# A change to a kernel

A Trainium2 kernel in raw Bass. Each change is traced through the code before it is run; then its result is given, and at the end why.

## The inputs

From the reference program:

~~~python
D_MODEL = 1024
BATCH = 1
SEQ = 256
DEPTH = 2
N_A = DEPTH // 2
N_B = DEPTH - N_A
CONV_WIDTH = 31
N_HEADS = 8
HEAD_DIM = 64
V_DIM = 2 * HEAD_DIM
QK_WIDTH = 2 * N_HEADS * HEAD_DIM
V_WIDTH = N_HEADS * V_DIM
N_BUCKETS = 32
MAX_DISTANCE = 128
Q_BLOCK = 128
N_EXPERTS = 16
N_GROUPS = 4
EXPERTS_PER_GROUP = N_EXPERTS // N_GROUPS
TOP_K = 2
D_EXPERT = 512
ALPHA = (2.0 * DEPTH) ** 0.25
BETA = (8.0 * DEPTH) ** -0.25
LN_EPS = 1e-5
DEPTH_2 = 1
ATTN_HEADS = 8
ATTN_KV_GROUPS = 2
IDX_HEADS = 4
IDX_DIM = 64
TOPK_MAX = 256
NUM_BUCKETS = 32
HGRN_HEADS = 4
HGRN_DIM = 128
HGRN_CHUNK = 64
CONV_W = 512
CONV_K = 3
D_FF = 4 * D_MODEL
ATTN_W = ATTN_HEADS * HEAD_DIM
KV_W = ATTN_KV_GROUPS * HEAD_DIM
HGRN_W = HGRN_HEADS * HGRN_DIM
N_BRANCH = 3
EPS = 1e-6
SPLITS = (ATTN_W, KV_W, KV_W,
          IDX_HEADS * IDX_DIM, IDX_DIM, IDX_HEADS,
          HGRN_W, HGRN_W, HGRN_W, HGRN_W,
          CONV_W, CONV_W, CONV_W,
          N_BRANCH * D_MODEL)
def setup_inputs(seed=0):
    out = dict(first_inputs(seed))
    for name, value in second_inputs(seed + 1).items():
        if name != "x":
            out[name + "_2"] = value
    return out
def setup_inputs(seed=0):
    import zlib
    import numpy as np
    out = dict(_drawn_inputs(seed))
    spreads = {}
    factors = {'b_subln_g': 2.743,
     'q_norm_g_2': 8.0,
     'k_norm_g_2': 8.0,
     'hgrn_norm_g_2': 8.0,
     'ln_mlp_g_2': 3.355}
    for name, (base, spread) in spreads.items():
        noise = np.random.default_rng([zlib.crc32(name.encode()), seed]).standard_normal(out[name].shape)
        drawn = base * np.exp(spread * noise) if base else spread * noise
        out[name] = __import__('jax').numpy.asarray(drawn.astype(out[name].dtype))
    for name, factor in factors.items():
        out[name] = (out[name] * factor).astype(out[name].dtype)
    return out
~~~

## The kernel

This version passes the check below. Parts that the changes do not touch are left out, as marked.

~~~python
from contextlib import ExitStack
import math
import concourse.bass as bass
from concourse import mybir
F32 = mybir.dt.float32
F32R = mybir.dt.float32r
I32 = mybir.dt.int32
ALU = mybir.AluOpType
ACT = mybir.ActivationFunctionType
AX = mybir.AxisListType.X
P = 128
D = 1024
T = 256
NT = T // P
KD = D // P
HALF = 512
RING = 3
BLK = 4096
# ... lines 19 to 34 left out
EXPERTS = 16
GROUPS = 4
PER_GROUP = EXPERTS // GROUPS
PAIRS = EXPERTS // 2
# ... lines 39 to 57 left out
BETWEEN = {0: ("hg",), 1: ("gates", 0), 2: ("gates", 1), 3: ("gates", 2), 4: ("gates", 3), 5: ("gates", 4),
# ... lines 59 to 68 left out
def program(nc, a, out):
    ctx = ExitStack()
    with ctx:
# ... lines 72 to 74 left out
        def sem(name):
            if name not in sems:
                sems[name] = ctx.enter_context(nc.semaphore(name))
            return sems[name]
# ... lines 79 to 81 left out
        xtok = sb("xtok", [P, NT, D])
# ... lines 83 to 93 left out
        ident = sb("ident", [P, P])
# ... lines 95 to 122 left out
        with nc.sbuf_tensor("wslots", [P, 2, BLK], F32) as wslots, nc.sbuf_tensor("moe_x", [P, 2, D], F32) as moe_x, \
                nc.sbuf_tensor("y_r", [P, 2, D], F32) as y_r:
            pass
        w_hi = [sb(f"w_hi{i}", [P, BLK // 2]) for i in range(2)]
        w_lo = [sb(f"w_lo{i}", [P, BLK // 2]) for i in range(2)]
        with nc.sbuf_tensor("x_rep", [P, 3, STACK, REACH], F32) as x_rep:
            pass
        x_hi = sb("x_hi", [P, KD, T])
        x_lo = sb("x_lo", [P, KD, T])
# ... lines 132 to 180 left out
        NG = NT * GROUPS
# ... lines 182 to 193 left out
        xg = [moe_x[:, i, :].rearrange("p (c n) -> p c n", c=KD) for i in range(2)] + [take(KD, P)]
# ... lines 195 to 255 left out
        mixed = res
# ... lines 257 to 270 left out
        sel = tiny(NG, PER_GROUP)
# ... lines 272 to 329 left out
        def bank(label):
            return banks[uses[label][0]]
        def claim(pe, label, i=0):
            if uses[label][1] or uses[label][2]:
                pe.wait_ge(bank_free[uses[label][0]], nth(label, i))
        def ready(eng, label, i=0):
            eng.wait_ge(bank_ready[uses[label][0]], nth(label, i) + 1)
        def freed(eng, label, i=0):
            eng.wait_ge(bank_free[uses[label][0]], nth(label, i) + 1)
        def full(ins, label):
            ins.then_inc(bank_ready[uses[label][0]], 1)
# ... lines 341 to 471 left out
        blocks, order = {}, []
        slot_due, held = [0] * len(slots), [None] * len(slots)
        dense_n = [0]
        def add(label, src, cols, read, per=0, slot=None):
# ... lines 476 to 520 left out
        for name, c0 in (("cc", C_CC), ("ch", C_CH), ("cb", C_CB)):
# ... lines 522 to 535 left out
        hi_made, lo_made, hi_read = ([sem(f"w_{what}{hb}") for hb in range(2)] for what in
                                     ("hi_made", "lo_made", "hi_read"))
        lo0_read = sem("w_lo0_read")
# ... lines 539 to 545 left out
        def nth_split(label, i=0):
# ... lines 547 to 559 left out
        def ring_half(label, hb):
            b = blocks[label]
            n = half_rows(label) * b["cols"]
            return slots[b["slot"]][:, hb * n:(hb + 1) * n]
        def part(which, label, hb):
            return which[hb][:, 0:half_rows(label) * blocks[label]["cols"]]
# ... lines 566 to 573 left out
        def low(eng, ops, label, hb, i=0, pieces=1):
            eng.wait_ge(hi_made[hb], nth_split(label, i) + 1)
            first, later = split_before[label]
            if hb == 0 and first is not None:
                eng.wait_ge(lo0_read, nth_split(label, i))
            elif first is not None:
                if isinstance(i, int) and i == 0:
                    multiplied(eng, *first)
                elif later is not None:
                    multiplied(eng, later, i - 1)
                else:
                    multiplied(eng, first[0], i)
            n = half_rows(label) * blocks[label]["cols"] // pieces
            for j in range(pieces):
                x = slice(j * n, (j + 1) * n)
                last = ops.tensor_tensor(part(w_lo, label, hb)[:, x].bitcast(F32R), ring_half(label, hb)[:, x],
                                         part(w_hi, label, hb)[:, x], ALU.subtract)
            last.then_inc(lo_made[hb], 1)
        def block(label):
            b = blocks[label]
            w = slots[b["slot"]][:, 0:BLK if b["cols"] != IKW else KD * IKW]
            return w.rearrange("p (k n) -> p k n", n=b["cols"])
        def landed(pe, label, i=0):
            b = blocks[label]
            pe.wait_ge(slot_landed[b["slot"]], b["due"] + 16 * b["per"] * i)
        def half_read(eng, label):
            kind, l, e = label
            eng.wait_ge(sem("half_read"), 2 * PAIRS * l + 2 * (e // 2) + ("gate", "up").index(kind) + 1)
        def was_read(eng, label, i=0):
            r = blocks[label]["read"]
            if label in splits:
                for hb in range(2):
                    eng.wait_ge(lo_made[hb], nth_split(label, i) + 1)
# ... lines 607 to 614 left out
        def over_pairs(eng, body, begin=None):
            with eng.Fori(0, ROUNDS - 1) as r:
                if begin is not None:
                    begin(r)
                with eng.Fori(0, PAIRS) as u:
                    body(r, u, r * PAIRS + u + 1)
# ... lines 621 to 628 left out
        def mirrored(x):
            first = x.offset + x.shape[-1] - 1
            return bass.AP(x.tensor, first, [list(d) for d in x.ap[:-1]] + [[-1, x.shape[-1]]])
        def unit_heads(u):
# ... lines 633 to 643 stand in the diff
                src = b["src"] if src is None else src
                if len(src.shape) == 4:
                    name, g = label
                    to = block(label).rearrange("p k (m n) -> p k m n", m=2)
                    for m, signal in enumerate((sem(f"{name}_half"), slot_landed[b["slot"]])):
                        sp.dma_start(to[:, :, m, :], src[:, :, m, :]).then_inc(signal, 16)
# ... lines 650 to 654 left out
            def stream(first, last):
                for label in order[first:last]:
                    slot_free(label)
                    load(label)
            def load_half(label, hb):
                b = blocks[label]
                n = BLK // b["cols"] // 2
                k = slice(hb * n, (hb + 1) * n)
                sp.dma_start(block(label)[:, k, :], b["src"][:, k, :]).then_inc(slot_landed[b["slot"]], 16)
            def experts(l):
                first = [(MOE_BLOCKS[n][0], l, MOE_BLOCKS[n][1]) for n in MOE_FIRST[l]]
                for label in first:
                    slot = blocks[label]["slot"]
                    if slot >= RING + 2:
# ... lines 669 to 678 left out
                        else:
                            for b in range(4):
                                ready(sp, ("oT", b))
# ... lines 682 to 722 left out
            def keep_gated(c, n, signal):
                sp.dma_start(gated.ap()[:, c:c + n, :], hpad[:, c:c + n, :]).then_inc(sem(signal), 16)
# ... lines 725 to 773 left out
        def _(pool):
            g = nc.gpsimd
            g.memset(ident[:], 0.0).then_inc(sem("c0"), 1)
            g.memset(ones[:], 1.0).then_inc(sem("c0"), 1)
# ... lines 778 to 781 left out
            pool.wait_ge(sem("c0"), 2)
            g.affine_select(out=ident[:], in_=ident[:], compare_op=ALU.not_equal, fill=1.0, base=0,
                            pattern=[[-1, P]], channel_multiplier=1).then_inc(sem("ident"), 1)
# ... lines 785 to 823 left out
            def load_row(at, src, l, signal):
                pool.dma_start(at, src[l:l + 1, :].broadcast_to([P, D])).then_inc(sem(signal), 16)
# ... lines 826 to 848 left out
            low(pool, g, FIRST_BEHIND[1], 0, pieces=4)
# ... lines 850 to 861 left out
            for label in ("hq", "hi", "cc", "ch", "cb", "hg", *[("gates", j) for j in range(6)]):
                for hb in range(2):
                    low(pool, g, label, hb, pieces=4)
            for label in (*[("branch", br) for br in BRANCHES], ("out", 0)):
                for hb in range(1 if label[0] == "branch" else 2):
                    low(pool, g, label, hb, pieces=4)
        @blk.scalar
        def _(act):
# ... lines 870 to 874 left out
            def copy(dst, src):
                return s.activation(dst, src, ACT.Copy)
            def scaled(dst, src, c, gain, shift):
                if gain is None:
                    return copy(dst, src)
                if gain == R_SUBG:
                    return s.activation(dst, src, ACT.Copy, scale=pcol[:, R_SUBG:R_SUBG + 1])
                if shift is None:
                    return s.activation(dst, src, ACT.Copy, scale=pcol[:, gain + c:gain + c + 1])
                return s.activation(dst, src, ACT.Identity, scale=pcol[:, gain + c:gain + c + 1],
                                    bias=pcol[:, shift + c:shift + c + 1])
            def router_tile(name, t, halves):
                for half in halves:
                    ready(act, (name, 2 * t + half))
                    free(copy(router_x(t)[:, 4 * half:4 * half + 4, :],
                              bank((name, 2 * t + half))[:].rearrange("p (c n) -> p c n", c=4)), (name, 2 * t + half))
            def permuted(name, t):
# ... lines 892 to 908 stand in the diff
                if splits[label] != (0, 0):
                    act.wait_ge(hi_read[hb], nth_split(label, i))
                copy(part(w_hi, label, hb).bitcast(F32R), ring_half(label, hb)).then_inc(hi_made[hb], 1)
            def highs(label, i=0):
                for hb in range(2):
                    high(label, hb, i)
# ... lines 915 to 918 left out
            def second_tile(n):
                at = int(n[2:]) // 2
                act.wait_ge(sem("res_whole"), at + 1)
                s.activation(xtok[:, 1, :], res[:, 1, :], ACT.Identity, accum_out=tile_sum).then_inc(sem("tile_sum"), 1)
# ... lines 923 to 926 left out
                s.activation(xtok[:, 1, :], res[:, 1, :], ACT.Square, scale=-1.0, bias=mv[:, 1, 0:1],
                             accum_out=mv[:, 1, 1:2]).then_inc(sem("ln_var"), 1)
                act.wait_ge(sem("ln_var"), NT * (int(n[2:]) + 1))
                s.activation(rstd[:, 1, 0:1], mv[:, 1, 1:2], ACT.Sqrt, scale=1.0 / D, bias=eps_ln[:]).then_inc(sem("ln_std"), 1)
            def std(n, eps, ts=range(NT)):
# ... lines 932 to 939 stand in the diff
                            (R_CW2, a["conv_w_2"][0])):
                src = chunks(src)
                par(params[r0:r0 + src.shape[0], 0, :], src, "par_rows")
            par(params[0:B1_ROWS, 1, :], chunks(a["a_b_pw1"]), "par_rows")
# ... lines 944 to 947 left out
            highs(("pw1", "g", 0))
            ready(act, "params")
            copy(pcol[:, 0:R_SUBG], bank("params")[:, 0:R_SUBG])
# ... lines 951 to 953 left out
            copy(wdw[:], bank("taps")[:, 0:CONV * KD])
            free(copy(wcol, bank("taps")[:, 2 * P:4 * P].rearrange("p (q c g) -> p q c g", q=STEPS, c=KD)), "taps")
            highs(("pw1", "a", 1))
            freed(act, "params")
            act.wait_ge(sem("ident"), 1)
            def gate(half, units):
                for n in units:
                    c = R_B1 + KD + 4 * half + n
                    from_ = ("pw1", "g", half, n // 2)
# ... lines 963 to 975 left out
            free(copy(line[0:2 * HEADS, :], mirrored(bank("line")[0:2 * HEADS, 0:BIAS_SPAN])), "line")
            freed(act, "line")
            act.dma_start(lines.ap()[:, 0:BIAS_SPAN], line[0:2 * HEADS, :]).then_inc(sem("lines"), 16)
            highs(("pw1", "g", 1))
            gate(1, (0, 1))
            high(("pw2", 0), 0)
            gate(1, (2, 3))
            high(("pw2", 0), 1)
# ... lines 984 to 998 left out
            for q in range(4):
# ... lines 1000 to 1005 left out
                copy(x_hi[:, c, :].bitcast(F32R), conv[:, c, :]).then_inc(sem("conv_hi"), 1)
            highs(("pw2", 1))
            def experts(l):
# ... lines 1009 to 1038 left out
                def over_copies(r, u, n):
# ... lines 1040 to 1052 left out
                    copy(hxT[:, 0, :, :], banks[7][:].rearrange("p (j n) -> p j n", j=4)).then_inc(sem(f"over_copies{l}"), 1)
# ... lines 1054 to 1071 left out
            second_tile("ln1")
# ... lines 1073 to 1109 left out
            def heads_high(b, dst, channels, ts):
                ready(act, ("oT", b))
                n = ts.stop - ts.start
                s.activation(dst[:, channels, ts].bitcast(F32R), bank(("oT", b))[:].rearrange("p (c t) -> p c t", t=n), ACT.Copy,
                             scale=pcol[:, R_SUBG:R_SUBG + 1]).then_inc(sem("x_hi"), 1)
# ... lines 1115 to 1282 left out
            for n in range(len(LEVELS) + 1):
# ... lines 1284 to 1288 left out
                for t in range(NT if n in BETWEEN else 0):
                    use_ = (*BETWEEN[n], t)
# ... lines 1291 to 1295 left out
                if n == len(LEVELS) - 1:
                    freed(act, ("yaT", 1))
                    copy(x_hi[:, 0:4, :].bitcast(F32R), yaT).then_inc(sem("ya_hi"), 1)
                if coming:
                    high(coming, 1)
                if n == 0:
                    ready(act, ("yaT", 0))
                    free(copy(yaT[:, 0:2, :], bank(("yaT", 0))[:].rearrange("p (c t) -> p c t", c=2)), ("yaT", 0))
            ready(act, "lev01")
            free(copy(att01, bank("lev01")[:].rearrange("p (h t) -> p h t", h=HH)), "lev01")
            act.wait_ge(sem("yc"), 1)
            copy(x_hi[:, 4:8, :].bitcast(F32R), ycT).then_inc(sem("yc_hi"), 1)
            for t in range(NT):
                if t == 0:
                    high(("branch", 2), 0)
# ... lines 1311 to 1313 left out
            high(("branch", 2), 1)
            high(("branch", 1), 0)
            for b in range(2):
                ready(act, ("yhT", b))
                copy(x_hi[:, 2 * b:2 * b + 2, :].bitcast(F32R), bank(("yhT", b))[:].rearrange("p (c t) -> p c t", c=2))\
                    .then_inc(sem("yh_hi"), 1)
            high(("branch", 1), 1)
            highs(("out", 0))
            high_T("mixed")
            highs(("out", 1))
            highs(("mu", 0), 0)
            mean_square("rm1", "mixed_in", (1, 2))
            high_T("rm1", R_MLP2)
            def mlp(i, following):
# ... lines 1328 to 1336 left out
                highs(("mu", 1), i)
                hidden_high(0)
                highs(("md", 0), i)
                hidden_high(1)
                highs(("md", 1), i)
                if following:
                    highs(("mu", 0), i + 1)
            with act.Fori(0, 3) as i:
# ... lines 1345 to 1364 stand in the diff
                for _ in range(times):
                    mm(bank(label)[:, 0:cols], ident[:], moving[:, 0:cols], start=True, stop=True)
            def split_product(label, units, w_moves, xh=x_hi, xl=x_lo, i=0, start=True, stop=True, between=None,
                              steps=None, arrives=None, order=None, heads=None):
                rows_, n_units = half_rows(label), len(units)
                order = order or [(hb, u) for hb in range(2) for u in range(n_units)]
                for at_, (hb, u) in enumerate(order):
# ... lines 1372 to 1375 left out
                    opening, closing = (hb not in [o[0] for o in some] for some in (order[:at_], order[at_ + 1:]))
                    if opening:
                        pe.wait_ge(hi_made[hb], nth_split(label, i) + 1)
                        if arrives is not None:
                            pe.wait_ge(sem("x_hi"), ROUNDED[arrives] + 2 * (hb + 1))
                    wide_ = dict(n=blocks[label]["cols"])
                    wh, wl = (part(w, label, hb).rearrange("p (k n) -> p k n", **wide_).bitcast(F32R) for w in (w_hi, w_lo))
                    use_, cols, xs, ws, *place = units[u]
                    at, opens, closes = place or (0, True, True)
                    if hb == 0 and start and opens:
                        claim(pe, use_, i)
                    for n, (x_, w_) in enumerate(((xh, wh), (xl, wh), (xh, wl))):
                        if heads is not None and (hb, u) in heads and n < 2:
                            b = heads[hb, u]
                            if n == 0:
                                pe.wait_ge(sem("x_hi"), ROUNDED["oT"] + b + 1)
                            else:
                                freed(pe, ("oT", b))
                        if n == 1 and opening and arrives is not None:
                            for b in (2 * hb, 2 * hb + 1):
                                freed(pe, (arrives, b))
                        if n == 2 and opening:
                            pe.wait_ge(lo_made[hb], nth_split(label, i) + 1)
                        for k in range(rows_):
                            xk = x_[:, hb * rows_ + k, xs].bitcast(F32R)
                            wk = w_[:, k, ws]
                            still, moving = (xk, wk) if w_moves else (wk, xk)
                            last = mm(bank(use_)[0:still.shape[1], at:at + cols], still, moving,
                                      start=start and opens and (hb, n, k) == (0, 0, 0),
                                      stop=stop and closes and (hb, n, k) == (1, 2, rows_ - 1))
                            if n == 2 and k == 0 and opening and closing:
                                last.then_inc(hi_read[hb], 1)
                        if n == 1 and closing and not opening:
                            last.then_inc(hi_read[hb], 1)
                    if hb == 0 and closing:
                        last.then_inc(lo0_read, 1)
                    if hb and not isinstance(blocks[label]["read"], str):
                        if closes:
                            full(last, use_)
                    elif hb and closing:
                        last.then_inc(sem(blocks[label]["read"]), 1)
            def linear_tok(name, label, cols=HALF, i=0, **more):
                whole = name if isinstance(name, tuple) else (name,)
                split_product(label, [((*whole, t), cols, slice(t * P, (t + 1) * P), slice(0, cols)) for t in range(NT)],
                              True, i=i, **more)
            def linear_T(name, label, n0=0, **more):
# ... lines 1422 to 1437 stand in the diff
                tr(bank("params")[:, 0:R_ROWS], params[0:R_ROWS, 0, :], ident[0:R_ROWS, 0:R_ROWS])
                full(tr(bank("params")[:, R_B1:R_SUBG + 1], params[0:B1_ROWS + 1, 1, :], ident[0:B1_ROWS + 1, 0:B1_ROWS + 1]),
                     "params")
                pe.wait_ge(sem("par_taps"), 16 * 2)
                claim(pe, "taps")
                for n in range(2):
                    tr(bank("taps")[:, n * 124:(n + 1) * 124], wst[0:124, n, :], ident[0:124, 0:124])
                pe.wait_ge(sem("par_stack"), 16 * STEPS)
                pe.wait_ge(sem("hpad0"), 3)
                for n in range(2):
                    last = tr(bank("taps")[:, (2 + n) * P:(3 + n) * P], wstack[:, n, :], ident[:])
                full(last, "taps")
            pw1("g", 0, between=parameters)
# ... lines 1451 to 1453 left out
            claim(pe, "line")
            full(mm(bank("line")[0:2 * HEADS, :], tables[:], onehot[0:33, :], start=True, stop=True), "line")
            pw1("a", 1)
            pw1("g", 1, order=[(hb, 2 * m + n) for m in range(2) for hb in range(2) for n in range(2)])
            def over_channels(name, still, src, channels, first=False, last_=False):
                for k in channels:
                    ins = mm(bank(name)[:, 0:T], still[:], src[:, k, :], start=first and k == channels[0],
                             stop=last_ and k == channels[-1])
                if last_:
                    full(ins, name)
            claim(pe, "conv_mean")
            for n, c in enumerate(PE_CHUNKS):
                claim(pe, ("tap", c))
                pe.wait_ge(sem("stacked"), n + 1)
                pe.wait_ge(sem(f"moved{c % 3}"), 16 * STACK * (2 if c > 4 else 1))
                for q in range(STEPS):
                    for g in range(STACK):
                        last = mm(bank(("tap", c))[g * STRIP:(g + 1) * STRIP, 0:T], stacked(c)[:, q, g, :],
                                  shifted_rows(c)[:, g, STACK * q:STACK * q + T], start=q == 0, stop=q == STEPS - 1)
                full(last, ("tap", c))
# ... lines 1474 to 1479 left out
            claim(pe, "conv_var")
            pe.wait_ge(sem("conv_added"), 2)
            over_channels("conv_var", mean_w, squares(0), (0, 1), first=True)
            claim(pe, "conv_rest")
# ... lines 1484 to 1509 left out
            def norm_T(name, src=res, made="xhat", before=0):
# ... lines 1511 to 1513 left out
                for t in range(NT):
                    pe.wait_ge(sem(f"{name}_{made}"), t + 1)
                    for b in range(4):
# ... lines 1517 to 1519 left out
                        if t == NT - 1:
                            full(last, (name, b))
            def experts(l):
                n = f"ln{2 * l}"
                claim(pe, ("router", l))
                pe.wait_ge(sem("par_router"), 48)
                for t in range(NT):
                    tile_T(n, t, res, "xhat")
                    for k in range(KD):
                        if k % 4 == 0:
                            freed(pe, (n, 2 * t + k // 4))
                        last = mm(bank(("router", l))[:, t * EXPERTS:(t + 1) * EXPERTS], router_x(t)[:, k, :],
                                  rw[:, k, :], start=k == 0, stop=k == KD - 1)
                full(last, ("router", l))
                warm(("rank", l), 2)
                pe.wait_ge(sem("chosen"), l + 1)
                r = bank(("rank", l))
                mm(r[:, 0:16], earlier[:], chosen[:, 0, :], start=True, stop=True)
                mm(r[:, 16:32], ones[:], chosen[:, 0, :], start=True, stop=False)
                full(mm(r[:, 16:32], earlier[:], chosen[:, 1, :], start=False, stop=True), ("rank", l))
                claim(pe, ("totals", l))
                for t in range(NT):
                    last = mm(bank(("totals", l))[:, 0:EXPERTS], ones[:], chosen[:, t, :], start=t == 0, stop=t == NT - 1)
                full(last, ("totals", l))
                def pick(b, sel, gates_u):
                    for t in range(NT):
                        tr(b[:, t * P:(t + 1) * P], sel[:, t, :], ident[:])
                    for t in range(NT):
                        last = mm(b[:, T:T + 2], sel[:, t, :], gates_u(t), start=t == 0, stop=t == NT - 1)
                    return last
                def gather(b, sel, chunks, at_=lambda n, t: None):
                    width = sel.shape[2]
                    for i, c in enumerate(chunks):
                        for n, rows_ in enumerate((tok_hi, tok_lo)):
                            for t in range(NT):
                                at_(n, t)
                                last = mm(b[:, i * width:(i + 1) * width], rows_[:, t, c * P:(c + 1) * P].bitcast(F32R),
                                          sel[:, t, :].bitcast(F32R), start=(n, t) == (0, 0), stop=(n, t) == (1, NT - 1))
                    return last
                def pair_product(b, k_range, still, moving, at_k=lambda k: None, half_at=None):
                    for k in range(k_range):
                        at_k(k)
                        for half in range(2):
                            last = mm(b[half * CAP:(half + 1) * CAP, :], still(k)[:, half * CAP:(half + 1) * CAP],
                                      moving(half, k), start=k == 0, stop=k == k_range - 1)
                        if k == half_at:
                            last.then_inc(sem("half_read"), 1)
# ... lines 1567 to 1579 stand in the diff
                            b = bank(("xg", l, 0, r))
                            if n == 0:
                                claim(pe, ("xg", l, 0, r))
                            else:
                                pe.wait_ge(sem("tok_lo"), 4 * l + 2 * (r // 2) + 2)
                            for i in range(2):
                                c = 2 * r + i
# ... lines 1587 to 1593 stand in the diff
                            if n:
                                full(last, ("xg", l, 0, r))
                def into(kind, u):
                    claim(pe, (kind, l, u))
                    for half in range(2):
                        landed(pe, (kind, l, 2 * u + half))
                    full(pair_product(bank((kind, l, u)), KD, lambda k: xg[u % 3][:, k, :],
                                      lambda half, k: block((kind, l, 2 * u + half))[:, k, :],
                                      lambda k: freed(pe, ("xg", l, u // 2, k // 2)) if k % 2 == 0 else None,
                                      half_at=KD // 2 - 1), (kind, l, u))
                def hidden_T(u):
                    claim(pe, ("hT", l, u))
                    freed(pe, ("up", l, u))
                    for j in range(4):
                        last = tr(bank(("hT", l, u))[:, j * P:(j + 1) * P], hx[:, 0, j * P:(j + 1) * P], ident[:])
                    full(last, ("hT", l, u))
                def down(u):
# ... lines 1611 to 1613 left out
                    for h in range(2):
                        claim(pe, ("y", l, u, h))
                        full(pair_product(bank(("y", l, u, h)), 4, lambda j: hxT[:, 0, j, :],
                                          lambda half, j: block(("down", l, 2 * u + half))[:, j, h * HALF:(h + 1) * HALF]),
                             ("y", l, u, h))
                def placed(b, buf, t, h):
                    for n, y in enumerate((y_hi, y_lo)):
                        last = mm(b, sel_T[:, buf, t * P:(t + 1) * P].bitcast(F32R),
                                  y[:, h * HALF:(h + 1) * HALF].bitcast(F32R), start=n == 0, stop=n == 1)
                    return last
                def scatter(u):
# ... lines 1625 to 1627 left out
                    for t in range(NT):
                        for h in range(2):
                            claim(pe, ("sc", l, u, t, h))
                            full(placed(bank(("sc", l, u, t, h))[:], u % 2, t, h), ("sc", l, u, t, h))
# ... lines 1632 to 1635 left out
                for u in range(PAIRS):
# ... lines 1637 to 1678 left out
                with pe.If(more > 0):
# ... lines 1680 to 1683 left out
                    pe.wait_ge(sem(f"over_steps{l}"), 4 * PAIRS * (ROUNDS - 1))
# ... lines 1685 to 1999 left out
            def branch(br, cs, steps=None, order=None):
                split_product(("branch", br), [(("branch", br, t, h), HALF, slice(t * P, (t + 1) * P), slice(h * HALF, (h + 1) * HALF))
                                               for t in range(NT) for h in range(2)], True, x_hi[:, cs, :], x_lo[:, cs, :],
                              steps=steps, order=order)
# ... lines 2004 to 2014 left out
            branch(1, slice(0, 4), order=[(hb, 2 * t + h) for t in range(NT) for hb in range(2) for h in range(2)])
            norm_T("mixed", mixed, "rows")
            linear_tok(("out", 0), ("out", 0), arrives="mixed")
            linear_tok(("out", 1), ("out", 1), order=[(hb, t) for t in range(NT) for hb in range(2)])
            norm_T("rm1", before=3)
            def mlp(i, first=False, last_=False, arrives=None):
# ... lines 2021 to 2023 left out
                hidden(0, arrives=arrives)
# ... lines 2025 to 2030 left out
            mlp(0, first=True, arrives="rm1")
# ... lines 2032 to 2035 left out
        def _(dve):
# ... lines 2037 to 2042 left out
            def lows(label, i=0):
                for hb in range(2):
                    low(dve, v, label, hb, i)
            def router_half(name):
# ... lines 2047 to 2054 stand in the diff
                    if gain is None:
                        last = v.tensor_tensor(x_lo[:, cs, :].bitcast(F32R),
                                               bank((name, b))[:].rearrange("p (c t) -> p c t", c=2), x_hi[:, cs, :],
                                               ALU.subtract)
                    else:
                        for c in (2 * b, 2 * b + 1):
                            g_ = gain if gain == R_SUBG else gain + c
                            last = v.scalar_tensor_tensor(x_lo[:, c, :].bitcast(F32R),
                                                          bank((name, b))[:, c % 2 * T:c % 2 * T + T],
                                                          pcol[:, g_:g_ + 1], x_hi[:, c, :],
                                                          ALU.mult, ALU.subtract)
                    free(last, (name, b))
            def half_stats(t, h):
                return v.bn_stats(stats[:, t, h, :], res[:, t, h * HALF:(h + 1) * HALF])
            def moments(n, t, last):
                link(last)
                v.bn_aggr(mv[:, t, :], stats[:, t, :, :]).then_inc(sem("ln_var"), 1)
            def bcast(x, *shape):
                return x.broadcast_to([P, *shape])
# ... lines 2074 to 2081 stand in the diff
                from_ = ("pw1", "a", half, n // 2)
                ready(dve, from_)
                freed(dve, ("pw1", "g", half, n // 2))
                v.scalar_tensor_tensor(hpad[:, c, CONV - 1:CONV - 1 + T], bank(from_)[:, n % 2 * T:n % 2 * T + T],
                                       pcol[:, R_B1 + c:R_B1 + c + 1], sig[:, n, :], ALU.add, ALU.mult)\
                    .then_inc(sem("glu"), 1)
            def glu_done(half):
                dve.wait_ge(sem("glu"), 4 * half + 4)
                for n in range(2):
                    free(v.tensor_copy(marks[:, 2 * half + n:2 * half + n + 1], eps_ln[:]), ("pw1", "a", half, n))
            tapped, before = [0], {}
            def tap(c, j):
# ... lines 2094 to 2097 left out
                else:
                    dve.wait_ge(sem("conv_tap"), before[c])
                    ins = v.scalar_tensor_tensor(conv[:, c, :], hpad[:, c, j:j + T], wdw[:, j * KD + c:j * KD + c + 1],
# ... lines 2101 to 2110 left out
            for j in range(CONV):
                if j in LOW_AT:
                    low(dve, v, ("pw1", "g", 1), LOW_AT.index(j))
# ... lines 2114 to 2121 left out
            low(dve, v, ("pw2", 0), 0)
            low(dve, v, ("pw2", 0), 1)
# ... lines 2124 to 2143 left out
            def exact(q):
                x = conv[:, 2 * q:2 * q + 2, :]
                dve.wait_ge(sem("conv_sq"), q + 1 + (q == 3))
                ins = v.tensor_tensor(x, x, bcast(bank("conv_rest")[:, 0:T].unsqueeze(1), 2, T), ALU.subtract)
# ... lines 2148 to 2183 left out
            def tile_rows(n, t):
# ... lines 2185 to 2187 left out
                for half in range(2):
                    cols = slice(half * HALF, (half + 1) * HALF)
# ... lines 2190 to 2193 left out
            def remainder(n, t, half):
                ks = slice(4 * half, 4 * half + 4)
# ... lines 2196 to 2246 left out
            def experts(l):
# ... lines 2248 to 2252 left out
                se = bcast(sel.unsqueeze(3), NG, PER_GROUP, PER_GROUP)
                sj = bcast(sel.unsqueeze(2), NG, PER_GROUP, PER_GROUP)
# ... lines 2255 to 2260 left out
                link(v.scalar_tensor_tensor(best_two, place, 1.5, sel, ALU.is_lt, ALU.mult))
                link(v.tensor_reduce(gscore.rearrange("p t g -> p (t g)"), best_two, AX, ALU.add))
                link(v.tensor_reduce(gbest, gscore, AX, ALU.max))
                for t in range(NT):
                    ins = v.scalar_tensor_tensor(gkey[:, t, :], gscore[:, t, :], gbest[:, t:t + 1], first_g[:],
# ... lines 2266 to 2268 left out
                for t in range(NT):
                    g_ = slice(t * GROUPS, (t + 1) * GROUPS)
                    ins = v.scalar_tensor_tensor(place[:, g_, :], bcast(gkey[:, t, :].unsqueeze(2), GROUPS, PER_GROUP),
# ... lines 2272 to 2284 left out
                def select(q, t):
                    return v.tensor_tensor(sel_r[:, q % 2, t, :].rearrange("p (e n) -> p e n", e=4).bitcast(F32R),
                                           bcast(iota[:].unsqueeze(1), 4, CAP),
                                           bcast(rank1[:, t, 4 * q:4 * q + 4].unsqueeze(2), 4, CAP), ALU.is_equal)
# ... lines 2289 to 2292 left out
                                           bcast(rank1[:, :, bass.ds(2 * u, 2)].unsqueeze(3), NT, 2, CAP), ALU.is_equal)
                ready(dve, ("rank", l))
                r = bank(("rank", l))
                free(v.scalar_tensor_tensor(rank1.rearrange("p t e -> p (t e)"), r[:, 0:NT * EXPERTS], 1.0,
# ... lines 2297 to 2303 stand in the diff
                ready(dve, ("totals", l))
                free(v.tensor_scalar(over[:, 0:EXPERTS], bank(("totals", l))[:, 0:EXPERTS], CAP + 0.5, None, ALU.is_gt),
                     ("totals", l))
                freed(dve, ("totals", l))
# ... lines 2308 to 2318 left out
                def lower_y(b, h):
                    cols = slice(h * HALF, (h + 1) * HALF)
                    return v.tensor_tensor(y_lo[:, cols].bitcast(F32R), b, y_hi[:, cols], ALU.subtract)
                def scattered(u):
                    for t in range(NT):
                        for h in range(2):
                            ready(dve, ("sc", l, u, t, h))
                            cols = slice(h * HALF, (h + 1) * HALF)
                            b = bank(("sc", l, u, t, h))[:]
                            if u == 0:
                                ins = v.scalar_tensor_tensor(res[:, t, cols], res[:, t, cols], ALPHA, b, ALU.mult, ALU.add)
                            else:
                                ins = v.tensor_tensor(res[:, t, cols], res[:, t, cols], b, ALU.add)
                            free(ins, ("sc", l, u, t, h))
                    for t in range(NT):
                        for h in range(2):
                            freed(dve, ("sc", l, u, t, h))
                picked(0)
                whole_rows(l)
# ... lines 2338 to 2344 stand in the diff
                    freed(dve, ("selT", l, u))
                    ready(dve, ("up", l, u))
                    free(v.scalar_tensor_tensor(hidden_rows(hx[:, 0, :]), by_hidden(sg[:, 0, :]),
                                                slot_gates[:, u % 2, :], by_hidden(bank(("up", l, u))[:]),
                                                ALU.mult, ALU.mult), ("up", l, u))
                    if u + 1 < PAIRS:
                        picked(u + 1)
                    for h in range(2):
                        dve.wait_ge(sem("y_hi"), 2 * PAIRS * l + 2 * u + h + 1)
                        free(lower_y(bank(("y", l, u, h))[:], h), ("y", l, u, h))
                scattered(PAIRS - 1)
# ... lines 2356 to 2359 left out
                def over_steps(r, u, n):
# ... lines 2361 to 2370 left out
                    for t in range(NT):
                        for h in range(2):
                            cols = slice(h * HALF, (h + 1) * HALF)
                            b = banks[4 + 2 * t + h][:]
                            last = v.tensor_tensor(res[:, t, cols], res[:, t, cols], b, ALU.add)
                    last.then_inc(sem(f"over_steps{l}"), 1)
                with dve.If(more > 0):
                    over_pairs(dve, over_steps, over_round)
                    dve.wait_ge(sem(f"over_steps{l}"), 4 * PAIRS * (ROUNDS - 1))
# ... lines 2380 to 2385 left out
            layer_norm_tok("ln1")
            low_T("ln1")
            low(dve, v, ("k", 0), 1)
# ... lines 2389 to 2433 left out
            def heads_low(b, dst_hi, dst, channels, ts):
                low_Ts[0] += 1
                dve.wait_ge(sem("x_hi"), low_Ts[0])
# ... lines 2437 to 2508 left out
            for t in range(NT):
                for half in range(2):
                    cols = slice(half * HALF, (half + 1) * HALF)
# ... lines 2512 to 2539 left out
            for qt in range(NT):
# ... lines 2541 to 2545 left out
                for hh in range(1, IDX_HEADS):
                    ins = v.scalar_tensor_tensor(acc, relus[:, hh, 0:n], iws[:, qt, hh:hh + 1], acc, ALU.mult, ALU.add)
# ... lines 2548 to 2571 left out
            for t in range(NT):
# ... lines 2573 to 2577 left out
                for twice in range(2):
                    ins = v.tensor_tensor(kd[:, t, :, twice * HD:(twice + 1) * HD], o, bcast(kg[:].unsqueeze(1), 2, HD),
# ... lines 2580 to 2647 left out
            def masked_in(n):
                for t in range(NT):
# ... lines 2650 to 2655 left out
                    if n:
                        ins = v.tensor_tensor(attT[:, t], attT[:, t], masked, ALU.add)
# ... lines 2658 to 2662 left out
            def decayed(n, b):
# ... lines 2664 to 2670 left out
                else:
                    ins = v.tensor_tensor(e_[:, :, half:], g_[:, :, half:], mid, ALU.subtract)
# ... lines 2673 to 2690 left out
            v.tensor_tensor(x_lo[:, 0:4, :].bitcast(F32R), yaT, x_hi[:, 0:4, :], ALU.subtract).then_inc(sem("ya_lo"), 1)
# ... lines 2692 to 2711 left out
            def gated(br, t):
                for h in range(2):
# ... lines 2714 to 2720 left out
                    elif br == 1:
                        ins = v.tensor_tensor(mixed[:, t, h * HALF:(h + 1) * HALF], gates[:, h, t, :], g_, ALU.add)
# ... lines 2723 to 2727 left out
            v.tensor_tensor(x_lo[:, 4:8, :].bitcast(F32R), ycT, x_hi[:, 4:8, :], ALU.subtract).then_inc(sem("yc_lo"), 1)
# ... lines 2729 to 2784 left out
            for t in range(NT):
                for h in range(2):
                    cols = slice(h * HALF, (h + 1) * HALF)
                    ins = v.tensor_tensor(res[:, t, cols], xtok[:, t, cols], bank(("md", t, h))[:], ALU.add)
# ... lines 2789 to 2819 left out
~~~

## The check

Each version is built for the chip and then run in the instruction-level simulator with its race detector on. The run must end, and the outputs must be finite and agree with the reference within bounds. A version can fail by a data race, a semaphore race, a deadlock, NaN or inf, wrong values, a read of memory that it has not written, or a refusal by the build. The simulator fills memory that was never written with NaN and refuses most reads of bytes that still belong to an earlier tile.

## Change 1, to the kernel above

~~~diff
--- before.py
+++ after.py
@@ -633,11 +633,15 @@
             return 4 * (u // 2) + u % 2, 4 * (u // 2) + u % 2 + 2
         @blk.sync
         def _(sp):
-            sp.dma_start(xtok[:], a["x"][0].rearrange("(t p) d -> p t d", p=P)).then_inc(sem("x_in"), 16)
+            def load_x(hb):
+                cols = slice(hb * HALF, (hb + 1) * HALF)
+                sp.dma_start(xtok[:, :, cols], a["x"][0].rearrange("(t p) d -> p t d", p=P)[:, :, cols])\
+                    .then_inc(sem(f"x_in{hb}"), 16)
             def load(label, src=None):
                 b = blocks[label]
                 if label == order[0]:
                     for hb, signal in enumerate((sem("first_half"), slot_landed[b["slot"]])):
+                        load_x(hb)
                         k = slice(hb * KD // 2, (hb + 1) * KD // 2)
                         sp.dma_start(block(label)[:, k, :], b["src"][:, k, :]).then_inc(signal, 16)
                     return
@@ -892,17 +896,15 @@
                 act.wait_ge(sem(f"{name}_tok"), t + 1)
                 s.activation(by_chunk(tok_hi[:])[:, t].bitcast(F32R), chunk_rows(res[:])[:, t], ACT.Copy,
                              scale=rstd[:, t, 1:2]).then_inc(sem("tok_hi"), 1)
-            def high_T(name, gain=None, shift=None):
-                for b in range(4):
+            def high_T(name, gain=None, shift=None, bs=range(4)):
+                for b in bs:
                     ready(act, (name, b))
                     for c in (2 * b, 2 * b + 1):
                         last = scaled(x_hi[:, c, :].bitcast(F32R), bank((name, b))[:, c % 2 * T:c % 2 * T + T], c, gain,
                                       shift)
                     last.then_inc(sem("x_hi"), 1)
             def high(label, hb, i=0):
-                if label == order[0] and hb == 0:
-                    act.wait_ge(sem("first_half"), 16)
-                elif label == order[0] or hb == 0:
+                if label == order[0] or hb == 0:
                     landed(act, label, i)
                     if label[0] in ("k", "q"):
                         act.wait_ge(sem(f"{label[0]}_half"), 16 * (label[1] + 1))
@@ -932,8 +934,16 @@
                 for t in ts:
                     act.wait_ge(sem("ln_var"), NT * int(n[2:]) + t + 1)
                     s.activation(rstd[:, t, 0:1], mv[:, t, 1:2], ACT.Sqrt, bias=eps[:]).then_inc(sem("ln_std"), 1)
-            high_T("x")
-            highs(("pw1", "a", 0))
+            def first_high():
+                act.wait_ge(sem("first_half"), 16)
+                n = BLK // 4
+                for q, signal in enumerate((sem("first_hi"), hi_made[0])):
+                    copy(w_hi[0][:, q * n:(q + 1) * n].bitcast(F32R), ring_half(order[0], 0)[:, q * n:(q + 1) * n])\
+                        .then_inc(signal, 1)
+            high_T("x", bs=(0, 1))
+            first_high()
+            high_T("x", bs=(2, 3))
+            high(order[0], 1)
             for r0, src in ((R_CLG, a["a_ln_g"]), (R_CLB, a["a_ln_b"]), (R_BDW, a["a_b_dw"]),
                             (R_MIXG, a["ln_mix_g"]), (R_MIXB, a["ln_mix_b"]), (R_FFNG, a["ln_ffn_g"]),
                             (R_FFNB, a["ln_ffn_b"]), (R_MIX2, a["ln_mix_g_2"]), (R_MLP2, a["ln_mlp_g_2"]),
@@ -1345,20 +1355,18 @@
                 mlp(i, True)
             mlp(3, False)
         CONSTS = 8
-        ROUNDED = {"x": 0, "ln1": 4, "oT": 8, "rm0": 12, "mixed": 16, "rm1": 20}
+        ROUNDED = {"ln1": 4, "oT": 8, "rm0": 12, "mixed": 16, "rm1": 20}
         @blk.tensor
         def _(pe):
             mm, tr = nc.tensor.matmul, nc.tensor.transpose
-            def transposes(name, src):
-                for b in range(4):
+            def transposes(name, src, bs):
+                for b in bs:
                     claim(pe, (name, b))
                     for c in (2 * b, 2 * b + 1):
                         for t in range(NT):
                             at = c % 2 * T + t * P
                             last = tr(bank((name, b))[:, at:at + P], src[:, t, c * P:(c + 1) * P], ident[:])
                     full(last, (name, b))
-                for b in range(4):
-                    freed(pe, (name, b))
             masks = blockmask[:, 0:4, :].rearrange("p n t -> p (n t)")
             def warm(label, times, moving=masks, cols=HALF):
                 claim(pe, label)
@@ -1422,16 +1430,61 @@
                 split_product(label, [((name, n0 + n), T, slice(0, T), slice(n * P, (n + 1) * P)) for n in range(4)],
                               False, **more)
             pe.wait_ge(sem("ident"), 1)
-            pe.wait_ge(sem("x_in"), 16)
-            transposes("x", xtok)
+            warm(("pw1", "a", 0, 0), 12, ident, P)
+            pe.wait_ge(sem("x_in0"), 16)
+            transposes("x", xtok, (0, 1))
             warm(("pw1", "a", 0, 0), 3, xtok[:, 0, 0:HALF])
+            def first_product():
+                label = order[0]
+                wh, wl = ([part(w, label, hb).rearrange("p (k n) -> p k n", n=HALF).bitcast(F32R) for hb in range(2)]
+                          for w in (w_hi, w_lo))
+                def products(n, x_, w_, hb, ks, opens=False, closes=False):
+                    use_ = (*label, n // 2)
+                    for k in ks:
+                        last = mm(bank(use_)[:, n % 2 * T:n % 2 * T + T], w_[hb][:, k, n * P:(n + 1) * P],
+                                  x_[:, 4 * hb + k, :].bitcast(F32R), start=opens and n % 2 == 0 and k == ks[0],
+                                  stop=closes and n % 2 == 1 and k == ks[-1])
+                    return last
+                for n in range(2):
+                    claim(pe, (*label, n))
+                pe.wait_ge(sem("x_hi"), 2)
+                pe.wait_ge(sem("first_hi"), 1)
+                for n in range(4):
+                    products(n, x_hi, wh, 0, (0, 1), opens=True)
+                pe.wait_ge(sem("x_in1"), 16)
+                transposes("x", xtok, (2, 3))
+                pe.wait_ge(hi_made[0], 1)
+                for n in range(4):
+                    products(n, x_hi, wh, 0, (2, 3))
+                for b in range(2):
+                    freed(pe, ("x", b))
+                for n in range(4):
+                    last = products(n, x_lo, wh, 0, range(4))
+                last.then_inc(hi_read[0], 1)
+                pe.wait_ge(lo_made[0], 1)
+                for n in range(4):
+                    last = products(n, x_hi, wl, 0, range(4))
+                last.then_inc(lo0_read, 1)
+                pe.wait_ge(sem("x_hi"), 4)
+                pe.wait_ge(hi_made[1], 1)
+                for n in range(4):
+                    products(n, x_hi, wh, 1, range(4))
+                for b in (2, 3):
+                    freed(pe, ("x", b))
+                for n in range(4):
+                    last = products(n, x_lo, wh, 1, range(4))
+                last.then_inc(hi_read[1], 1)
+                pe.wait_ge(lo_made[1], 1)
+                for n in range(4):
+                    last = products(n, x_hi, wl, 1, range(4), closes=True)
+                    if n % 2:
+                        full(last, (*label, n // 2))
             def pw1(kind, half, **more):
                 split_product(("pw1", kind, half),
                               [(("pw1", kind, half, n // 2), T, slice(0, T), slice(n * P, (n + 1) * P), n % 2 * T, n % 2 == 0, n % 2 == 1)
                                for n in range(4)],
                               False, **more)
-            pe.wait_ge(sem("c0"), 2)
-            pw1("a", 0, arrives="x")
+            first_product()
             def parameters():
                 pe.wait_ge(sem("par_rows"), 16 * 12)
                 claim(pe, "params")
@@ -1567,13 +1620,13 @@
                     return last
                 def selected(u):
                     claim(pe, ("selT", l, u))
-                    pe.wait_ge(sem(f"sel{l}"), 2 * (u // 2) + NT)
+                    pe.wait_ge(sem("sel"), PAIRS * l + 2 * (u // 2) + NT)
                     full(pick(bank(("selT", l, u)), sel_r[:, u // 2 % 2, :, u % 2 * P:(u % 2 + 1) * P],
                               lambda t: gates16[:, t, 2 * u:2 * u + 2]), ("selT", l, u))
                 def gathered(q, r):
                     claim(pe, ("xg", l, q, r))
                     full(gather(bank(("xg", l, q, r)), sel_r[:, q % 2], (2 * r, 2 * r + 1),
-                                lambda n, t: pe.wait_ge(sem(f"sel{l}"), 2 * q + NT)), ("xg", l, q, r))
+                                lambda n, t: pe.wait_ge(sem("sel"), PAIRS * l + 2 * q + NT)), ("xg", l, q, r))
                 def gathered_first():
                     for n, rows_ in enumerate((tok_hi, tok_lo)):
                         for r in range(4):
@@ -1587,7 +1640,7 @@
                                 for t in range(NT):
                                     if n == 0:
                                         pe.wait_ge(sem("tok_hi"), 2 * l + t + 1)
-                                        pe.wait_ge(sem(f"sel{l}"), t + 1)
+                                        pe.wait_ge(sem("sel"), PAIRS * l + t + 1)
                                     last = mm(b[:, i * T:(i + 1) * T], rows_[:, t, c * P:(c + 1) * P].bitcast(F32R),
                                               sel_r[:, 0, t, :].bitcast(F32R), start=(n, i, t) == (0, 0, 0),
                                               stop=(n, i, t) == (1, 1, NT - 1))
@@ -2047,8 +2100,8 @@
                 ready(dve, (name, 2))
                 free(v.tensor_copy(router_x(1)[:, 0:4, :], bank((name, 2))[:].rearrange("p (c n) -> p c n", c=4)), (name, 2))
             low_Ts = [0]
-            def low_T(name, gain=None):
-                for b in range(4):
+            def low_T(name, gain=None, bs=range(4)):
+                for b in bs:
                     low_Ts[0] += 1
                     dve.wait_ge(sem("x_hi"), low_Ts[0])
                     cs = slice(2 * b, 2 * b + 2)
@@ -2074,8 +2127,10 @@
             v.memset(tables[32:33, :], MASKED).then_inc(sem("table_ahead"), 1)
             dve.wait_ge(sem("ident"), 1)
             v.tensor_reduce(strips[:], ident[:].rearrange("p (j m) -> p m j", j=STACK), AX, ALU.add).then_inc(sem("table_ahead"), 1)
-            low_T("x")
-            for label in (("pw1", "a", 0), ("pw1", "g", 0), ("pw1", "a", 1)):
+            for hb in range(2):
+                low_T("x", bs=(2 * hb, 2 * hb + 1))
+                low(dve, v, ("pw1", "a", 0), hb)
+            for label in (("pw1", "g", 0), ("pw1", "a", 1)):
                 lows(label)
             def glu(half, n):
                 c = 4 * half + n
@@ -2297,7 +2352,7 @@
                                             place.rearrange("p g e -> p (g e)"), ALU.add, ALU.mult), ("rank", l))
                 freed(dve, ("rank", l))
                 for t in range(NT):
-                    select(0, t).then_inc(sem(f"sel{l}"), 1)
+                    select(0, t).then_inc(sem("sel"), 1)
                 remainder(f"ln{2 * l}", 1, 0)
                 for t in range(NT):
                     remainder(f"ln{2 * l}", t, 1)
@@ -2338,7 +2393,7 @@
                 for u in range(PAIRS):
                     if u % 2 == 0 and u + 2 < PAIRS:
                         for t in range(NT):
-                            select(u // 2 + 1, t).then_inc(sem(f"sel{l}"), 1)
+                            select(u // 2 + 1, t).then_inc(sem("sel"), 1)
                     if u:
                         scattered(u - 1)
                     freed(dve, ("gate", l, u))
~~~

### Trace

1. Hunks in order.
 - SP: one `xtok` load under `x_in` becomes two column halves under `x_in0`/`x_in1`, interleaved with the two halves of `order[0]`.
 - ACT: `high_T` gains `bs`; `high` loses its `first_half` branch; `first_high` copies `w_hi[0]` in two pieces under `first_hi` and `hi_made[0]`.
 - PE: `ROUNDED` loses "x"; `transposes` gains `bs` and loses its `freed` loop; a 12-matmul warm is added; `first_product` replaces `pw1("a", 0, arrives="x")`; the `c0` wait goes.
 - DVE: `low_T` gains `bs`, and lows of `("pw1","a",0)` alternate with it.
 - `sel{l}` becomes one `sel` with base `PAIRS * l`.

2. SP. `load_x(0)` fills `xtok[:, :, 0:512]`, then weight rows k 0..3 signal `first_half`, then `load_x(1)` fills columns 512:1024, then rows 4..7 signal `slot_landed`. Each semaphore receives 16 from exactly one DMA here, so no completion mixes with another. Source and destination slices are both [128, 2, 512]. Every printed reader of `x_in` was the single PE wait, now renamed.

3. Do the PE reads of `xtok` match the halves? `transposes("x", xtok, (0, 1))` touches c = 0..3, columns 0:512, after `x_in0`; the second warm reads `xtok[:, 0, 0:HALF]`, the same half. c = 4..7 follow `pe.wait_ge(sem("x_in1"), 16)`. No byte of the second half is read early.

4. The new warm reads `ident` as stationary and `ident[:, 0:128]` as moving, after `pe.wait_ge(sem("ident"), 1)`. It writes 128 columns of the bank of `("pw1","a",0,0)`, fp32, legal for the TensorEngine. Its `claim` waits only if that bank had an earlier use. Question: could that earlier use be an `("x", b)`? Then the claim would wait for frees that PE has not yet made possible, and x transposes 2 and 3 would also land in an open accumulation. The bank table is in left-out lines; nothing printed puts the labels together, so no fault can be drawn from it.

5. The dropped `c0` wait guarded the `ones` and `ident` memsets. Pool runs `pool.wait_ge(sem("c0"), 2)` before the affine_select that increments `ident`, so `ident` >= 1 already implies `c0` >= 2. PE has that wait at its start, which keeps later use of `ones` ordered.

6. ACT by hand. `high_T("x", bs=(0,1))` brings `x_hi` to 2. `first_high` waits `first_half` 16; n = 4096/4 = 1024, so columns 0:1024 (rows k 0,1 at 512 each) signal `first_hi` and 1024:2048 (k 2,3) signal `hi_made[0]`. The half is 4 rows × 512 = 2048 columns, as `w_hi` holds. Does `hi_made[0]` = 1 cover the first piece? The ScalarE queue is strict FIFO as the Trainium skill's TensorE page states, but queue order alone is not a landing claim; PE also waits `first_hi` explicitly. DVE `low` waits only `hi_made[0]` and reads both pieces. `high_T` relies on the same engine-ordered completion, where `last.then_inc` covers two activations, and the increment is attached to the later instruction of one in-order datapath with one write port. No printed line lets the second write finish ahead of the first.

7. The rest of ACT: `high_T` b = 2,3 brings `x_hi` to 4; `high(order[0], 1)` takes the `landed` branch, the same wait as before for hb = 1. No printed call still uses `high(order[0], 0)`, so the lost branch is unused. The first block skipped the `hi_read` wait through `splits` (0, 0), or would have waited for a count of 0, so `first_high` loses nothing.

8. PE `first_product`, part one: claims, `x_hi` >= 2, `first_hi` >= 1. For n = 0..3, k = 0,1, it reads x_hi channels 0,1 and weight rows 0,1, all written. `start` is true only at n = 0 and n = 2, k = 0. The Trainium skill's PSUM page says `first_mm` clears bits over the whole 2 KiB bank without clearing data, and a matmul on a clear bit overwrites. n = 1 writes columns 256:512 of the bank that n = 0 just cleared, so the warm's residue is overwritten, not added. n = 3 behaves likewise after n = 2.

9. Part two: transposes 2,3; `hi_made[0]` >= 1; k 2,3 with x_hi channels 2,3 (`x_hi` already 2). `freed` of x 0 and 1 means DVE's x_lo channels 0..3 exist, since `free(last, ...)` follows their writes. Then x_lo·wh and `hi_read[0]`; `lo_made[0]` >= 1; x_hi·wl and `lo0_read`. Half 1 waits `x_hi` 4, `hi_made[1]`, `freed` of 2 and 3, `lo_made[1]`. All three products over 8 chunks are present for each n: 24 matmuls.

10. Signals out: `hi_read[0]`, `hi_read[1]`, `lo0_read` each once, after the last read of the buffer concerned, the counts that `split_product` gave. `full` comes at n = 1 and n = 3, with `stop` at k = 3. The GLU's `ready(dve, from_)` on `("pw1","a",half,n//2)` shows that this product signals banks, not a named semaphore.

11. Is there a cycle among ACT, PE and DVE? DVE: x_lo 0,1 after `x_hi` 1,2; w_lo[0] after `hi_made[0]`; x_lo 2,3 after `x_hi` 3,4; w_lo[1] after `hi_made[1]`. ACT needs transposes 2,3, which PE issues after part one; part one needs only `x_hi` 2 and `first_hi`. PE's `lo_made[0]` needs only DVE's second step. Every edge points to earlier work. `low_Ts` ends at 4, so "ln1" still starts at `ROUNDED` 4.

12. `sel`: per layer, 2 initial increments plus u = 0, 2, 4 giving 2 each = 8 = PAIRS. Layer 0, q = 3 waits 8; layer 1 first waits are 9 and 10, q = 1 waits 12, q = 3 waits 16. All printed increments are DVE's, in program order, so layer 0 cannot satisfy a layer 1 wait.

13. Semaphore count: `x_in`, `sel0`, `sel1` leave; `x_in0`, `x_in1`, `first_hi`, `sel` enter, net one more. The total cannot be formed from the printed lines.

14. Weighing: no fault follows from the printed lines. The riskiest new access is PE's read of half-made `w_hi[0]`; `pe.wait_ge(sem("first_hi"), 1)` with k limited to 0,1 closes it. Remaining doubt sits in the unseen bank table and semaphore total. The forecast is a pass.

Verdict before the run: it passes the check (chance of passing: 83 in 100).

### Result

The version failed with a data race.

~~~text
RaceCondition: Single-core race (core 0)
WRITE(w_hi0) without proper synchronization with prior op READ(w_hi0) which is DVE instruction #5, but this WRITE is only synchronized with DVE instructions through #4.
Prior Instruction I-9185 : DVE TensorTensor wait:S[w_hi_made0]>=1 out=[dt.float32r@w_lo0_set:[[2048, 128], [1, 2048]]] in=[dt.float32@ring_set:[[12288, 128], [1, 2048]], dt.float32@w_hi0_set:[[2048, 128], [1, 2048]]] op=AluOpType.subtract  update:S[w_lo_made0]++1
Current Instruction I-1097 : ACT Activation wait:S[w_hi_read0]>=1 out=[dt.float32r@w_hi0_set:[[2048, 128], [1, 2048]]] in=[dt.float32@ring_set+4096:[[12288, 128], [1, 2048]], 0, 1, 0] func=ActivationFunctionType.Copy  update:S[w_hi_made0]++1
~~~

## Trying a fix

The prior read is DVE instruction #5, the subtract of `low(dve, v, ("pw1", "a", 0), 0)`, which reads all 2048 columns of `w_hi0` and increments `w_lo_made0`. The current write is ACT's next `high(..., 0)`, with only `w_hi_read0 >= 1`. That wait therefore has to vouch for DVE as well as PE. In `split_product` it does: `hi_read[hb]` is raised after the opening unit has waited for `lo_made[hb]`. The change's `last.then_inc(hi_read[0], 1)` precedes `pe.wait_ge(lo_made[0], 1)`, so PE can release the buffer while DVE still reads it. Half 1 has the same slip. A repair must put each `lo_made` wait before the release. Doing so in `first_product` restores the old meaning of `hi_read` without touching ACT's shared `high`.

~~~diff
--- before.py
+++ after.py
@@ -1459,8 +1459,8 @@
                 for b in range(2):
                     freed(pe, ("x", b))
+                pe.wait_ge(lo_made[0], 1)
                 for n in range(4):
                     last = products(n, x_lo, wh, 0, range(4))
                 last.then_inc(hi_read[0], 1)
-                pe.wait_ge(lo_made[0], 1)
                 for n in range(4):
                     last = products(n, x_hi, wl, 0, range(4))
@@ -1472,8 +1472,8 @@
                 for b in (2, 3):
                     freed(pe, ("x", b))
+                pe.wait_ge(lo_made[1], 1)
                 for n in range(4):
                     last = products(n, x_lo, wh, 1, range(4))
                 last.then_inc(hi_read[1], 1)
-                pe.wait_ge(lo_made[1], 1)
                 for n in range(4):
                     last = products(n, x_hi, wl, 1, range(4), closes=True)
~~~

Each `hi_read` increment now follows PE's wait for the matching `lo_made`, so ACT's overwrite is ordered after both readers. No count or buffer changes. The earlier waits should add no cycle: DVE's two lows need `hi_made` and x work already available, not the x_lo products they now precede. A second fault in left-out users of the renamed semaphores or in bank reuse could still appear, but a pass is more likely. Chance of passing: 88 in 100.

The patched version passed the check.

The run confirms that the race is gone; the patched version was not run on a chip, and the half 1 hunk was not tested alone. The patch adds more order than needed: both `x_lo`·`wh` loops now wait for `lo_made`, though they read no `w_lo`, so their overlap with DVE's subtraction is given up. Two phrases are too strong. "with only `w_hi_read0 >= 1`": `high` for half 0 also calls `landed(act, label, i)`. "A repair must put each `lo_made` wait before the release": a `lo_made` wait in ACT's `high` would also order the write.

## Why change 1 failed

The deciding rule comes from the code and the message: the waits or drains in front of a compute engine's rewrite of a buffer must together cover every other engine that reads it. ACT's copy has no `lo_made` wait of its own, so PE's signal has to carry DVE's read too.

A chip can be harmed: by the Trainium skill's overview, engines synchronise only through semaphores. An early overwrite would corrupt `w_lo[0]`.

The trace in hindsight. Step 10 went wrong: "each once, after the last read of the buffer concerned, the counts that `split_product` gave." It counted PE's reads of `w_hi` only and compared counts, not positions. DVE reads the same half in `low`.

The replaced code shows the position. `split_product` waits for `lo_made[hb]` at `n == 2 and opening`. With several units in the default order it increments at `n == 1 and closing and not opening`, in a later unit; with one unit it increments inside n == 2. Step 9 even listed the new order, `hi_read[0]` and then `lo_made[0]`, without asking who relied on the old one.

Step 14 then named the half-made `w_hi[0]` as the riskiest access, though `first_hi` covers it; the overwrite of that buffer was never traced. Its "no fault follows from the printed lines" was false too: the early increment, the DVE read in `low` and the `hi_read` wait in `high` are all printed.

To carry over. When a product loop is rewritten by hand, check for each "buffer read" signal every engine that reads the buffer, and that the signal still follows the wait that covered the other readers, or that the writer waits for those readers in another way. That the count is kept is not enough.
